# A change to a kernel

A Trainium2 kernel in raw Bass. Each change is traced through the code before it is run; then its result is given, and at the end why.

## The inputs

From the reference program:

~~~python
D_MODEL = 1024
BATCH = 1
SEQ = 512
DEPTH = 2
GRID_W = 64
CTX_LEN = 256
F32 = jnp.float32
EPS = 1e-6
NEG = -1e30
N_MOD = 9
FFN_RESIDUAL = 0.5
D_FF = 256 * math.ceil(8 * D_MODEL / 3 / 256)
HEAD_DIM = 64
A_Q_HEADS = D_MODEL // (2 * HEAD_DIM)
A_KV_HEADS = max(1, A_Q_HEADS // 4)
WINDOW = 128
BLOCK = 128
ROPE_BASE = 10000.0
R_DIM = 64
R_HEADS = D_MODEL // (2 * R_DIM)
R_CHUNK = 128
R_MIN_EXP = 5.0
A_Q_W = A_Q_HEADS * HEAD_DIM
A_KV_W = A_KV_HEADS * HEAD_DIM
R_W = R_HEADS * R_DIM
Q_WIDTHS = (A_Q_W, R_W, R_W)
KV_WIDTHS = (A_KV_W, A_KV_W, R_W, R_W)
Q_SIDE = sum(Q_WIDTHS)
IN_W = Q_SIDE + sum(KV_WIDTHS)
MIX_W = A_Q_W + R_W
HY_EMB = 33
HY_ORDER = 64
HY_SHORT = 3
HY_MAX_DECAY = math.log(1e-2) / 0.3
HY_MIN_DECAY = math.log(1e-2) / 1.5
N_EVEN = (DEPTH + 1) // 2
N_ODD = DEPTH // 2
kernel_name = 'hybrid_swa_retention_hyena_prefix_dit'
_drawn_inputs = setup_inputs
def setup_inputs(seed: int = 0) -> dict:
    key = jax.random.key(seed)
    ks = iter(jax.random.split(key, 32))
    D = D_MODEL
    def nrm(shape, s):
        return jax.random.normal(next(ks), shape, F32) * s
    expo = jnp.arange(R_HEADS, dtype=F32) + R_MIN_EXP
    decay0 = jnp.log(2.0 ** expo - 1.0)
    return {
        'x': nrm((BATCH, SEQ, D), 1.0),
        'c': nrm((BATCH, D), 1.0),
        'ctx': nrm((BATCH, CTX_LEN, D), 1.0),
        'c_ctx': nrm((D,), 1.0),
        'w_mod': nrm((DEPTH, D, N_MOD * D), 0.5 * D ** -0.5),
        'b_mod': nrm((DEPTH, N_MOD * D), 0.02),
        'norm_pre': 1.0 + nrm((DEPTH, 3, D), 0.02),
        'norm_post': 1.0 + nrm((DEPTH, 3, D), 0.02),
        'ffn_gate': nrm((DEPTH, 2, D, D_FF), D ** -0.5),
        'ffn_up': nrm((DEPTH, 2, D, D_FF), D ** -0.5),
        'ffn_down': nrm((DEPTH, 2, D_FF, D), D_FF ** -0.5),
        'mix_w_in': nrm((N_EVEN, D, IN_W), D ** -0.5),
        'attn_sink': nrm((N_EVEN, A_Q_HEADS), 0.5),
        'ret_decay': decay0 + nrm((N_EVEN, 2, R_HEADS), 0.1),
        'mix_w_out': nrm((N_EVEN, MIX_W, D), MIX_W ** -0.5),
        'hy_w_in': nrm((N_ODD, D, 3 * D), D ** -0.5),
        'hy_b_in': nrm((N_ODD, 3 * D), 0.02),
        'hy_short_w': nrm((N_ODD, HY_SHORT, 3 * D), HY_SHORT ** -0.5),
        'hy_short_b': nrm((N_ODD, 3 * D), 0.02),
        'hy_f0': nrm((N_ODD, HY_EMB, HY_ORDER), HY_EMB ** -0.5),
        'hy_fb0': nrm((N_ODD, HY_ORDER), 0.1),
        'hy_f1': nrm((N_ODD, HY_ORDER, HY_ORDER), HY_ORDER ** -0.5),
        'hy_fb1': nrm((N_ODD, HY_ORDER), 0.1),
        'hy_f2': nrm((N_ODD, HY_ORDER, HY_ORDER), HY_ORDER ** -0.5),
        'hy_fb2': nrm((N_ODD, HY_ORDER), 0.1),
        'hy_f3': nrm((N_ODD, HY_ORDER, 2 * D), 0.05 * HY_ORDER ** -0.5),
        'hy_freq': 1.0 + nrm((N_ODD, HY_ORDER), 0.02),
        'hy_bias': nrm((N_ODD, D), 1.0),
        'hy_w_out': nrm((N_ODD, D, D), D ** -0.5),
    }
def setup_inputs(seed=0):
    import zlib
    import numpy as np
    out = dict(_drawn_inputs(seed))
    spreads = {}
    factors = {'norm_pre': 3.172,
     'norm_post': 5.307,
     'attn_sink': 64.0,
     'hy_b_in': 6.024,
     'hy_short_b': 5.597,
     'hy_fb0': 4.56,
     'hy_fb1': 4.791,
     'hy_fb2': 2.941,
     'hy_freq': 8.0}
    for name, (base, spread) in spreads.items():
        noise = np.random.default_rng([zlib.crc32(name.encode()), seed]).standard_normal(out[name].shape)
        drawn = base * np.exp(spread * noise) if base else spread * noise
        out[name] = jnp.asarray(drawn.astype(out[name].dtype))
    for name, factor in factors.items():
        out[name] = (out[name] * factor).astype(out[name].dtype)
    return out
~~~

## The kernel

This version passes the check below. Parts that the changes do not touch are left out, as marked.

~~~python
from contextlib import ExitStack
import math
import numpy as np
import concourse.bass as bass
from concourse import mybir
F32 = mybir.dt.float32
F32R = mybir.dt.float32r
ALU = mybir.AluOpType
ACT = mybir.ActivationFunctionType
AX = mybir.AxisListType
P = 128
D = 1024
# ... lines 13 to 81 left out
        self.src, self.blocks, self.cols, self.mods = src, blocks, cols, mods
        self.first = 0
        self.unrolled = False
        self.quad = False
        self.following = None
class Mods:
    def __init__(self, first, layer, v, steps, who=0, other=None):
        self.first, self.layer, self.v, self.steps, self.who, self.other = first, layer, v, steps, who, other or {}
    def at(self, i):
        if isinstance(i, int) and i in self.other:
            v, who = self.other[i]
            return v, who
        return self.v + i, self.who
def build(nc, io):
    stages = []
    def stage(name, src, blocks, cols, mods=None):
        s = Stage(src, blocks, cols, mods)
        s.first = stages[-1][1].first + stages[-1][1].blocks if stages else 0
        stages.append((name, s))
        return s
    ffns = []
    for which, half0, down0 in [(0, Mods(2, 0, 2, 6), Mods(8, 0, 2, 4, 1, {3: (8, 0)})), (0, None, None)]:
        ffns.append([stage("gu", io["gate_up"][which, 0:24], 24, 1024, half0),
                     stage("dn", io["down_a"][which], 16, 768, down0),
                     stage("gu", io["gate_up"][which, 24:44], 20, 1024),
                     stage("dn", io["down_b"][which], 16, 640)])
    for s in (ffns[0][3], ffns[1][0], ffns[1][3]):
        s.unrolled = True
    mix_in = stage("mix_in", io["mix_in"], IN_TILES, 1024)
    mix_out = stage("mix_out", io["mix_out"], KT, 1024)
    for which, (half0, half1, down0) in [(1, (None, Mods(12, 1, 0, 5), None)), (2, (None, None, Mods(17, 1, 5, 4)))]:
        ffns.append([stage("gu", io["gate_up"][which, 0:24], 24, 1024, half0),
                     stage("dn", io["down_a"][which], 16, 768, down0),
                     stage("gu", io["gate_up"][which, 24:44], 20, 1024, half1),
                     stage("dn", io["down_b"][which], 16, 640)])
    hy_in = stage("hy_in", io["hy_in"], 24, 1024)
    hy_out = stage("hy_out", io["hy_out"], KT, 1024)
    ffns.append([stage("gu", io["gate_up"][3, 0:24], 24, 1024),
                 stage("dn", io["down_a"][3], 16, 768),
                 stage("gu", io["gate_up"][3, 24:44], 20, 1024),
                 stage("dn", io["down_b"][3], 16, 640)])
    total_blocks = stages[-1][1].first + stages[-1][1].blocks
    for s, following in ((mix_out, ffns[2][0]), (ffns[2][3], ffns[3][0]), (ffns[3][3], hy_in), (hy_out, ffns[4][0])):
        s.following, following.quad = following, True
        s.unrolled = True
    def cols_of(b):
        return next(s.cols for _, s in stages if s.first <= b < s.first + s.blocks)
    with ExitStack() as ctx:
        def sb(name, shape, dt=F32):
            return ctx.enter_context(nc.sbuf_tensor(name, shape, dt))
        def sem(name):
            return ctx.enter_context(nc.semaphore(name))
        with ExitStack() as r:
            taper = r.enter_context(nc.sbuf_tensor("taper", [P, 4, 2, 512], F32))
            pos = r.enter_context(nc.sbuf_tensor("pos", [P, 512], F32))
            hid_w = r.enter_context(nc.sbuf_tensor("hid_w", [P, 3, P], F32))
            hid = r.enter_context(nc.sbuf_tensor("hid", [P, 512], F32))
            hid_arg_t = r.enter_context(nc.sbuf_tensor("hid_arg_t", [P, 512], F32))
            turns = r.enter_context(nc.sbuf_tensor("turns", [P, 512], F32))
            c_wide = r.enter_context(nc.sbuf_tensor("c_wide", [P, KT, 32], F32))
        with ExitStack() as r:
            h_hi = r.enter_context(nc.sbuf_tensor("h_hi", [P, KT, SEQ], F32R))
            h_lo = r.enter_context(nc.sbuf_tensor("h_lo", [P, KT, SEQ], F32R))
        filt = sb("filt", [P, 3, 4, 512])
        term = sb("term", [P, 2, 1024])
        x = sb("x", [P, KT, SEQ])
        raw = sb("raw", [P, RING, 1024])
        with ExitStack() as r:
            w_hi = r.enter_context(nc.sbuf_tensor("w_hi", [P, RING, 1024], F32R))
        spare_hi = sb("spare_hi", [P, RING, 1024])
        with ExitStack() as r:
            w_lo = r.enter_context(nc.sbuf_tensor("w_lo", [P, RING, 1024], F32R))
        spare_lo = sb("spare_lo", [P, RING, 1024])
        idle_hi, idle_lo = (v[:, 0:2, :].rearrange("p b c -> p (b c)") for v in (spare_hi, spare_lo))
        mod = sb("mod", [P, 2, NMOD, 2, KT])
        gain_in = sb("gain_in", [P, 2, 3, 2, KT])
        gain_out = sb("gain_out", [P, 2, 3, 2, KT])
        b_mod = sb("b_mod", [P, 2, NMOD, KT])
        g_pre = sb("g_pre", [P, 2, 3, KT])
        g_post = sb("g_post", [P, 2, 3, KT])
# ... lines 162 to 168 stand in the diff
        sumsq = sb("sumsq", [P, SEQ])
        rms = sb("rms", [P, 4])
        rinv = sb("rinv", [P, 4])
        full = sb("full", [P, 2, SEQ])
        rinv_wide = full[:, 0, :].rearrange("p (t c) -> p t c", t=4)
        warm = sb("warm", [P, 1])
        fb = sb("fb", [P, 4])
        sink = sb("sink", [P, HEADS])
        ret = sb("ret", [P, 2 * HEADS])
        log_decay = sb("log_decay", [P, 2 * HEADS])
        ls = sb("ls", [P, 6, 2 * HEADS])
        stats = sb("stats", [P, 2, 8])
        small = sb("small", [P, 6, 4])
        kept_ms, rms2, rinv2 = small[:, 0, :], small[:, 1, :], small[:, 2, :]
        filt_dram = nc.dram_tensor("filt_dram", (2, P, 3, 4, 512), F32).ap()
        scopes = []
        class region:
            def __enter__(self):
                scopes.append(ExitStack())
            def __exit__(self, *_):
                scopes.pop().close()
# ... lines 190 to 195 stand in the diff
                spare_post = rb("spare_post", [P, 5, SEQ])
            act_hi = rb("act_hi", [P, 12, SEQ], F32R)
            act_lo = rb("act_lo", [P, 12, SEQ], F32R)
            silu = square
            mod_raw = rb("mod_raw", [P, RING, 1024])
            mod_acc = rb("mod_acc", [P, 1024])
            mod_row = mod_acc[:, 0:256]
            kept_ctx = rb("kept_ctx", [P, CTX])
            kept_rinv = mod_acc[:, SEQ:2 * SEQ]
        with region():
            rv = rb("rv", [P, ALL // P, 512])
            rk = rb("rk", [P, 4, ALL])
            aq = rb("aq", [P, 4, SEQ])
            ak = rb("ak", [P, 4, ALL])
            with region():
                rb("inner", [P, 32 * 256])
                rq = rb("rq", [P, 4, SEQ])
                av = rb("av", [P, ALL // P, P])
                rot = rb("rot", [P, P])
                head_ones = rb("head_ones", [P, P])
            with region():
                hc_hi = rb("hc_hi", [P, KT, CTX], F32R)
                hc_lo = rb("hc_lo", [P, KT, CTX], F32R)
                rope = rb("rope", [P, 2, SEQ])
                rg = rb("rg", [P, 4, SEQ])
            with region():
                mask = rb("mask", [P, MASK_W])
                dist = rb("dist", [P, G_W])
                probs = rb("probs", [P, 2, 640])
                probs_t = rb("probs_t", [P, 4, 640])
                corner = rb("corner", [P, 2, P])
                decay_ctx = rb("decay_ctx", [P, 2, 2, SEQ])
                decay = [idle_hi[:, 0:G_W], idle_lo[:, 0:G_W]]
        with region():
            rb("kept", [P, KT, CTX])
            taps0 = rb("taps0", [P, POS_TILES, 512])
            made = rb("made", [P, 3, 4, 512])
            taps1 = rb("taps1", [P, POS_TILES, 512])
            f3 = rb("f3", [P, D])
            dft_f = rb("dft_f", [P, 2, 2, 2, P])
            taps = [taps0, taps1]
        with region():
            x0 = rb("x0", [P, KT, SEQ])
            u_t = rb("u_t", [P, KT, SEQ])
            u = rb("u", [P, 4, D])
            hy_cols = rb("hy_cols", [P, 5, 24])
            hy_bias = rb("hy_bias", [P, KT])
            zp = rb("zp", [P, 2, SEQ + 2])
            dft = rb("dft", [P, 2, 4, P])
            idft = rb("idft", [P, 4, HB])
            spectrum0 = rb("spectrum0", [P, 2, 4, 512])
            with region():
                short = rb("short", [P, 2, SEQ])
            with region():
                spectra = [spectrum0, rb("spectrum1", [P, 2, 4, 512])]
                u_f = [spectra[0], raw[:].rearrange("p b (m c) -> p (b m) c", c=512).rearrange("p (j m) c -> p j m c", j=2)]
                y_f = [spectra[1], spectra[0]]
        filters = [[filt[:, d] for d in range(3)],
                   [v.rearrange("p b (m c) -> p (b m) c", c=512) for v in (spare_hi[:, 0:2], spare_hi[:, 2:4], spare_lo[:, 0:2])]]
        psum = ctx.enter_context(nc.psum_tensor("psum", [P, 8, 512], F32))
        DOWN_BANK, STAT, RBC, MODP, MODT = (4, 3), 4, 5, 6, 7
        CTX_STAT, CTX_RBC = 6, 7
        ctx_wide = mod_row[:].rearrange("p (t c) -> p t c", t=2)
        raw_landed = [sem(f"raw_landed{i}") for i in range(RING)]
        hi_split, lo_split, block_done, result_read = map(sem, ("hi_split", "lo_split", "block_done", "result_read"))
        silu_ready, act_hi_ready, act_ready = map(sem, ("silu_ready", "act_hi_ready", "act_ready"))
        mod_landed = [sem(f"mod_landed{i}") for i in range(RING)]
        mod_used, mod_row_ready, mod_turned, mod_ready, mod_summed = map(
            sem, ("mod_used", "mod_row_ready", "mod_turned", "mod_ready", "mod_summed"))
        loaded, zeroed, c_ready = sem("loaded"), sem("zeroed"), sem("c_ready")
        c_loaded, x_loaded, ctx_loaded = sem("c_loaded"), sem("x_loaded"), sem("ctx_loaded")
        square_ready, square_used = sem("square_ready"), sem("square_used")
        stat_ready, rms_ready, rinv_ready, wide_ready, rbc_ready = map(
            sem, ("stat_ready", "rms_ready", "rinv_ready", "wide_ready", "rbc_ready"))
        norm_ready, full_ready, h_hi_ready, h_ready, x_ready = map(
            sem, ("norm_ready", "full_ready", "h_hi_ready", "h_ready", "x_ready"))
        stored = sem("stored")
        gain_ready, gain_sums, gained_ready, gain_summed = map(sem, ("gain_ready", "gain_sums", "gained_ready", "gain_summed"))
        ms_kept, rinv2_ready = sem("ms_kept"), sem("rinv2_ready")
        ms_ready, rms2_ready, wide2_ready, rbc2_ready = map(sem, ("ms_ready", "rms2_ready", "wide2_ready", "rbc2_ready"))
# ... lines 276 to 298 left out
        f3_landed, dft_landed, taps_sum, taps_ready = map(sem, ("f3_landed", "dft_landed", "taps_sum", "taps_ready"))
# ... lines 300 to 393 left out
        def _(pe):
# ... lines 395 to 416 left out
            def mod_sum(g):
                pe.wait_ge(mod_used, RING + KT * g + KT)
                for c in range(KT):
                    ins = pe.matmul(psum[:, MODP, c:c + 1], mod_acc[:, c * P:c * P + P], ones[:, 0:1],
# ... lines 421 to 530 left out
            def stat(src, T, first, last, bank, col=0):
                for t in range(T // P):
                    ins = pe.matmul(psum[:, bank, col + t:col + t + 1], src[:, t * P:t * P + P], ones[:, 0:1],
# ... lines 534 to 1222 left out
        def _(dve):
            at = {"p": 0, "f": 0, "norm": 0, "xr": 0, "pre": 0, "step": 0, "z": 3, "fused": 0}
            pending = None
            dve.memset(ones[:, :], 1.0).then_inc(zeroed, 1)
# ... lines 1227 to 2071 left out
~~~

## The check

Each version is built for the chip and then run in the instruction-level simulator with its race detector on. The run must end, and the outputs must be finite and agree with the reference within bounds. A version can fail by a data race, a semaphore race, a deadlock, NaN or inf, wrong values, a read of memory that it has not written, or a refusal by the build. The simulator fills memory that was never written with NaN and refuses most reads of bytes that still belong to an earlier tile.

## Change 1, to the kernel above

~~~diff
--- before.py
+++ after.py
@@ -162,7 +162,7 @@
         c_cols = sb("c_cols", [P, KT, 2])
         c_silu = sb("c_silu", [P, KT, 2])
         ident = sb("ident", [P, P])
-        ones = sb("ones", [P, P])
+        ones = sb("ones", [P, 1])
         eps = sb("eps", [P, 1])
         prod = sb("prod", [P, 2, SEQ])
         square = sb("square", [P, 2, SEQ])
@@ -190,6 +190,7 @@
         def rb(name, shape, dt=F32):
             return scopes[-1].enter_context(nc.sbuf_tensor(name, shape, dt))
         with region():
+            rb("line_pad", [P, 24])
             cx = rb("cx", [P, KT, CTX])
             y = rb("y", [P, KT, SEQ])
             with region():
~~~

### Trace

1. Hunk one alters `ones` from `[P, P]` to `[P, 1]`: 512 bytes per partition become 4, and every later allocation may move down by up to 508 bytes. Hunk two adds `rb("line_pad", [P, 24])` (96 bytes per partition) at the head of the first region, ahead of `cx`, `y`, `act_hi`, `act_lo`, `mod_raw`, `mod_acc` and `kept_ctx`. No semaphore, bank or instruction changes.

2. Does a use of `ones` need more than one column? The printed uses are `ones[:, 0:1]` in `mod_sum` and in `stat`, both as the moving operand with one output column (`c:c + 1`, `col + t:col + t + 1`). Column 0 still exists. `dve.memset(ones[:, :], 1.0).then_inc(zeroed, 1)` fills whatever shape it has, now `[128, 1]`. `head_ones` is a separate buffer. Row broadcasts have a wide operand of their own in `rinv_wide`. Other lines are left out; nothing printed asks for column 1 or above.

3. Space: the persistent part shrinks by 508 bytes and the first region grows by 96, so its end falls by 412 before any rounding. The other regions only fall. Float alignment holds, since 4 and 96 are multiples of 4, the size the Trainium skill's SBUF page asks of an fp32 operand.

4. Placement of the regions: `region.__exit__` runs `scopes.pop().close()`, which frees all of that region's tensors. The next region therefore starts at the same base; call it 0. The shrinking of `ones` moves all regions together and cannot change how they overlap. The pad moves only the first region, by +96 against the others.

5. First region, before: `cx` is `[P, KT, CTX]` = 8 * 256 * 4 = 8192 bytes at 0..8192, and `y` is at 8192..24576. After: the pad is at 0..96, `cx` at 96..8288, `y` at 8288..24672. `act_hi` and `act_lo` take 24576 bytes each, so `mod_raw` moves from 73728 to 73824.

6. Does another region rely on the old place of `cx`? The third region opens with `rb("kept", [P, KT, CTX])`. Its return value is not bound, its shape is exactly that of `cx`, and it stands first. Its only effect is to reserve bytes 0..8192 so that the tensors behind it miss the context. Next comes `taps0 = rb("taps0", [P, POS_TILES, 512])`, starting at 8192.

7. By hand with the new addresses: `cx` ends at 8288 and `taps0` begins at 8192. The overlap is 96 bytes, or 24 floats, on every partition. On the `cx` side it is plane 7, columns 232..255; on the `taps0` side it is tile 0, columns 0..23. `cx` plane 0 begins at 96, so the reservation now guards 96 bytes of pad instead of the tail.

8. Are both alive at once? The reservation has a purpose only if `cx` holds data, or is being filled, while `taps0` is in use. The filter scratch `taper`, `pos`, `hid_w` and `hid` sits in the scope whose bytes `h_hi` and `h_lo` reuse, which points to filter work ahead of the normalised streams. Context arrival has its own semaphore, `ctx_loaded`; the filter path has `taps_sum` and `taps_ready`. The DMA of `cx` and the writers and readers of `taps0` are in left-out lines, so the exact trip cannot be printed.

9. Could an existing wait order them? Before the change the two buffers were disjoint, so no wait was needed between the `cx` load and the tap writes. A wait on `ctx_loaded` belongs before the use of the context, and `taps_ready` before the use of the taps. The Trainium skill's DMA page says a transfer's data is known to have landed only at the full completion count, so issuing the load early orders nothing against a compute write. If some left-out wait did order the load first, the tap writes would destroy 24 context values in each partition.

10. Remaining region neighbours: in the second region `rv`, `rk`, `aq`, `ak` end at 45056, and `hc_hi`, `hc_lo`, `rope`, `rg` then end at 73728. That was the old start of `mod_raw`, which now starts at 73824, so the gap only opens. With RING read as 4, `inner`, `rq`, `av`, `rot`, `head_ones` end at 90112, and `mod_acc` moves up from there to 90208, again opening. Only a first-region tensor lying below a neighbour is harmed, and `cx` against `taps0` is that case.

11. Weighing: the shrunken `ones` closes on its printed uses and space closes. The pad breaks the match between `cx` and `kept`, so 96 bytes of the context alias the taps. The forecast is a data race between the `cx` traffic and the `taps0` accesses, met early in the filter work; corrupted context ranks second.

Verdict before the run: it fails with a data race (chance of passing: 7 in 100).

### Result

The version failed with a data race.

~~~text
RaceCondition: Single-core race (core 0)
WRITE(taps0) without proper synchronization with prior op WRITE(cx) that updates ctx_loaded to 16, but this WRITE only waited on ctx_loaded >= 0. The prior op is SDMA packets on HWDGE queue of Activation (qActDynamicHW) engines 0,1,2,3,4,5,6,7,8,9,10,11,12,13,14,15 (#6 on engine 0).
Prior Instruction I-11367 : ACT DMACopy out=[dt.float32@cx_set:[[2048, 128], [1, 2048]]] in=[dt.float32@in_ctx_set:[[2048, 128], [1, 2048]]] queue=qActDynamicHW mode=Copy oob_is_err=True cce_op=AluOpType.bypass single_packet=False ant_dge_precooked=True  update:S[ctx_loaded]+=16
Current Instruction I-14476 : DVE TensorTensor wait:S[taper_landed0]>=16 out=[dt.float32@taps0_set:[[4096, 128], [1, 512]]] in=[dt.float32@psum_set:[[4096, 128], [1, 512]], dt.float32@taper_set:[[4096, 128], [1, 512]]] op=AluOpType.mult  update:S[taps_ready]++1
~~~

## Trying a fix

Step 7 found this fault: the DVE WRITE(taps0), waiting on ctx_loaded >= 0, meets the ACT DMA's WRITE(cx) in the 96 shared bytes. The pad must shift every region equally. Padding only `kept` would leave the other regions shifted against the first.

~~~diff
--- before.py
+++ after.py
@@ -190,6 +190,6 @@
         def rb(name, shape, dt=F32):
             return scopes[-1].enter_context(nc.sbuf_tensor(name, shape, dt))
+        sb("line_pad", [P, 24])
         with region():
-            rb("line_pad", [P, 24])
             cx = rb("cx", [P, KT, CTX])
             y = rb("y", [P, KT, SEQ])
~~~

The pad stays directly ahead of `cx`, but is now persistent, so `kept` starts with `cx` again and `taps0` starts at its end. All region overlaps return to those of the passing kernel. The later regions rise by 96 bytes, yet `ones` gave back 508, so every end stays below its old place, allowing for small rounding. The remaining risk is a left-out use of `ones` beyond column 0, which the build of the failing version makes unlikely. Chance of passing: 94 in 100.

The patched version passed the check.

The run confirms the layout repair; the patched version was not run on a chip. It cures the fault and adds no wait. The pad's 96 bytes and the smaller `ones` are kept; given up is a shift of the first region against the others. No run tested `ones` alone. "The pad must shift every region equally" is too strong: for this race the same pad ahead of `kept` would also part `cx` from `taps0`, though no run tried it.

## Why change 1 failed

Two buffers whose accesses nothing orders need disjoint bytes. The layout code and the message's missing wait decide the case. Before the change, `kept` and `cx` had one size and one base, which kept `taps0` clear. On a chip, whichever write is later destroys the other's 24 floats per partition; the result is wrong if the overwritten buffer is read afterwards, and those reads are in left-out lines.

The trace in hindsight. The forecast was right. Step 6 decided it by matching the unbound `kept` to `cx`, and step 7 gave the 96-byte overlap.

Step 10 is false in "Only a first-region tensor lying below a neighbour is harmed, and `cx` against `taps0` is that case", if it is read as the one such case. `y` is also such a tensor: it now ends at 24672, while `aq` starts at 24576 and so does `made`, at 8192 + 16384, each newly overlapped by 96 bytes. `act_hi` is another: it now ends at 49248, while `taps1` and `hy_cols` start at 49152. Whether those are live together is not printed; the patched version lacks all these new overlaps.

Steps 8 and 9 rested on left-out lines. The message settles them: the `cx` load and the `taps0` write have no ordering wait. The corrupted-context branch of step 9 did not come first.

To carry over. When a change inserts or resizes a tensor in one of several regions that reuse the same base, recompute the offsets of any unbound placeholder tensor in the other regions and check that it still covers the buffer it reserves. Then check every later tensor of the moved region against its new neighbours too.
